# A change to a kernel

A Trainium2 kernel in Tile for eight cores. Each change is traced through the code before it is run; then its result is given, and at the end why.

## The inputs

From the reference program:

~~~python
D_MODEL = 1024
BATCH = 1
SEQ = 512
DEPTH = 1
HEAD_DIM = 64
NSA_HEADS = D_MODEL // 2 // HEAD_DIM
NSA_KV_GROUPS = 2
CMP_BLOCK = 32
CMP_STRIDE = 16
CMP_HIDDEN = 256
SEL_BLOCK = 64
SEL_TOPN = 16
NSA_WINDOW = 512
SWA_HEADS = D_MODEL // 2 // HEAD_DIM
SWA_KV_HEADS = 2
SWA_WINDOW = 128
REL_BUCKETS = 32
REL_MAX_DIST = 128
MEM_LEN = 256
XATTN_HEADS = 4
XATTN_HEAD_DIM = D_MODEL // XATTN_HEADS
D_FF = ((8 * D_MODEL // 3 + 127) // 128) * 128
NSA_WIDTH = NSA_HEADS * HEAD_DIM
NSA_KV_WIDTH = NSA_KV_GROUPS * HEAD_DIM
SWA_WIDTH = SWA_HEADS * HEAD_DIM
SWA_KV_WIDTH = SWA_KV_HEADS * HEAD_DIM
IN_WIDTH = NSA_WIDTH + 6 * NSA_KV_WIDTH + 3 * NSA_HEADS + SWA_WIDTH + 2 * SWA_KV_WIDTH + 2 * D_MODEL
Q_BLOCK = 128
EPS = 1e-6
NEG_INF = -1e30
FORCE = 1e4
kernel_name = 'hybrid_nsa_swa_sink_macaron_layer'
~~~

The reference program's inputs, by name, type and shape, before any split over the cores:

~~~text
x: bfloat16 [1, 512, 1024]
mem: bfloat16 [1, 256, 1024]
norm_ffn1: bfloat16 [1, 1024]
w1_gate: bfloat16 [1, 1024, 2816]
w1_up: bfloat16 [1, 1024, 2816]
w1_down: bfloat16 [1, 2816, 1024]
norm_mix: bfloat16 [1, 1024]
w_in: bfloat16 [1, 1024, 4120]
cmp_pe_k: bfloat16 [1, 32, 64]
cmp_w1_k: bfloat16 [1, 2048, 256]
cmp_w2_k: bfloat16 [1, 256, 64]
cmp_pe_v: bfloat16 [1, 32, 64]
cmp_w1_v: bfloat16 [1, 2048, 256]
cmp_w2_v: bfloat16 [1, 256, 64]
attn_sinks: bfloat16 [1, 8]
rel_bias: bfloat16 [32, 16]
w_up_a: bfloat16 [1, 512, 1024]
w_up_b: bfloat16 [1, 512, 1024]
w_out: bfloat16 [1, 1024, 1024]
norm_xattn: bfloat16 [1, 1024]
norm_mem: bfloat16 [1, 1024]
w_xq: bfloat16 [1, 1024, 1024]
w_xkv: bfloat16 [1, 1024, 2048]
w_xo: bfloat16 [1, 1024, 1024]
norm_ffn2: bfloat16 [1, 1024]
w2_gate: bfloat16 [1, 1024, 2816]
w2_up: bfloat16 [1, 1024, 2816]
w2_down: bfloat16 [1, 2816, 1024]
norm_final: bfloat16 [1024]
~~~

## The kernel

This version passes the check below. Parts that the changes do not touch are left out, as marked.

~~~python
import math
from contextlib import ExitStack
import numpy as np
import ml_dtypes
import concourse.bass as bass
from concourse import mybir
BF = mybir.dt.bfloat16
F32 = mybir.dt.float32
H = mybir.dt.float16
ACT = mybir.ActivationFunctionType
ALU = mybir.AluOpType
AX = mybir.AxisListType
GROUPS = [list(range(8))]
ALL = ("core_a", "core_b", "hbm")
D = 1024
EPS = 1e-6
NEG = -1e30
TABW = 1024
FS = 64.0
def input_shard_spec():
    return {
        "w1_gate": (None, None, ALL),
# ... lines 23 to 32 left out
def _bucket(d):
    d = np.maximum(d, 0)
    dm = np.maximum(d, 1).astype(np.float32)
    large = 16 + (np.log(dm / np.float32(16)) / np.float32(math.log(8.0)) * 16).astype(np.int32)
    large = np.minimum(large, 31)
    return np.where(d < 16, d, large)
# ... lines 39 to 54 left out
        for half in range(2):
# ... lines 56 to 58 left out
    for half in range(2):
# ... lines 60 to 62 left out
def kernel(tc, ins, outs, dbg=None):
    nc = tc.nc
    V, A, PE, G, SP = nc.vector, nc.scalar, nc.tensor, nc.gpsimd, nc.sync
# ... lines 66 to 69 left out
    W = {k: v[0] for k, v in ins.items() if len(v.shape) == 3}
    pid = nc.sync.partition_id()
    pidg = nc.gpsimd.partition_id()
    with ExitStack() as es:
        es.enter_context(tc.manual_schedule())
        sb = es.enter_context(tc.sbuf_pool(name="sb", bufs=1))
        wk = es.enter_context(tc.sbuf_pool(name="wk", bufs=2))
        dr = es.enter_context(tc.tile_pool(name="dr", bufs=1, space=bass.MemoryType.DRAM))
        pp = es.enter_context(tc.psum_pool(name="pp", bufs=6))
        pt = es.enter_context(tc.psum_pool(name="pt", bufs=2))
        def S(name, shape, dt=BF, tag=None, bufs=1):
            return sb.tile(shape, dt, name=name, tag=tag or name, bufs=bufs)
        def PS(shape, dt=F32):
            return pp.tile(shape, dt, name="ps", tag="ps")
        def PT(shape, dt=BF):
            return pt.tile(shape, dt, name="pst", tag="pst")
        def preload(f):
            A.preload_act_table(f)
        def fmaj(k):
            return W[k].rearrange("(k p) n -> p k n", p=128)
# ... lines 90 to 94 left out
        A.dma_start(out=rows1[:], in_=ins["norm_ffn1"][0].rearrange("(k p) -> k p", p=128))
        A.dma_start(out=cst[:, 0:128], in_=cst_d[:, 0:128])
        ident, idrev, rep, sel = cst[:, 0:128], cst[:, 128:256], cst[0:64, 256:512], cst[:, 512:536]
        def ffn_w(i, tag):
            t = S(f"wf{i}", [128, 8704], tag=tag)
            return (t[:, 0:2816].rearrange("p (k n) -> p k n", k=8), t[:, 2816:5632].rearrange("p (k n) -> p k n", k=8),
                    t[:, 5632:8704].rearrange("p (k n) -> p k n", k=3))
        def gu_load(i, wg, wu, h):
            for wt, k in ((wg, f"w{i}_gate"), (wu, f"w{i}_up")):
                SP.dma_start(out=wt[:, 4 * h:4 * h + 4, :], in_=fmaj(k)[:, 4 * h:4 * h + 4, :])
        def down_load(i, wd):
            SP.dma_start(out=wd[:, 0:2, :], in_=W[f"w{i}_down"][0:256, :].rearrange("(k p) n -> p k n", p=128))
            SP.dma_start(out=wd[0:96, 2, :], in_=W[f"w{i}_down"][256:352, :])
# ... lines 108 to 140 left out
        wAB = S("wAB", [128, 8, 1280], tag="r1")
        wC = S("wC", [128, 8, 792])
# ... lines 143 to 145 left out
        fence_d = dr.tile([1, 128], BF, name="fence_d")
        fence_h = dr.tile([1, 128], H, name="fence_h")
        nf = [0]
        def fence(ap):
            SP.dma_start(out=(fence_d if ap.dtype == BF else fence_h)[0:1, 8 * nf[0]:8 * nf[0] + 8], in_=ap)
            nf[0] += 1
# ... lines 152 to 165 left out
        sinkf = S("sinkf", [128, 2], F32)
        nsink = S("nsink", [128, 2], F32)
        kcS = S("kcS", [128, 2, 2, 64], H)
        def warm(n):
            ps = PT([128, 512], F32)
            for _ in range(n):
                PE.matmul(ps[:, 0:384], ident, cst[:, 0:384], start=True, stop=True)
# ... lines 173 to 175 left out
        for _ in range(8):
            PE.matmul(psz[:], wz[:, 0:128], wz[:], start=True, stop=True)
        def gcol(n):
            return gF[:, {3: 0, 1: 8, 2: 16, 4: 24, 5: 32}[n]:][:, 0:8]
        def sumsq(tiles, ss, t0):
            for t, xx in enumerate(tiles):
                junk = S(f"jk{nf[0]}{t0}{t}", [128, D], tag=f"jk{t % 2}")
                if t % 2 == 0:
                    A.activation(junk[:], xx, ACT.Square, accum_out=ss[:, t0 + t:t0 + t + 1])
                else:
                    V.scalar_tensor_tensor(junk[:], xx, 1.0, xx, ALU.mult, ALU.mult, accum_out=ss[:, t0 + t:t0 + t + 1])
        def rdiag(ss, n, nt):
            rt = S(f"rt{n}", [128, nt], F32)
            A.activation(rt[:], ss[:], ACT.Sqrt, bias=epst[:], scale=1.0 / D)
            rr = S(f"rr{n}", [128, nt], F32)
            V.reciprocal(rr[:], rt[:])
            dg = [wk.tile([128, 128], H, name=f"dg{t}", tag=f"dg{t}", bufs=1) for t in range(nt)]
            for t in range(nt):
                V.tensor_scalar(dg[t][:], ident, rr[:, t:t + 1], None, ALU.mult)
            return dg
# ... lines 196 to 201 left out
        NV = 5
        def xpose(a):
            for t in range(2):
                pv, pa = PS([128, NV, 128], BF), PS([128, 8 - NV, 128], BF)
                for ft in range(8):
                    PE.transpose((pv[:, ft, :] if ft < NV else pa[:, ft - NV, :]), xa[a][:, t, 128 * ft:128 * ft + 128], ident)
                hv = hT[a].rearrange("p k (r t q) -> p t k q r", r=4, t=2)[:, t]
                V.tensor_tensor(hv[:, 0:NV], pv[:].rearrange("p k (q r) -> p k q r", r=4),
                                g1F[:, 0:NV].unsqueeze(2).unsqueeze(3).to_broadcast([128, NV, 32, 4]), ALU.mult)
                for ft in range(NV, 8):
                    A.activation(hv[:, ft], pa[:, ft - NV, :].rearrange("p (q r) -> p q r", r=4), ACT.Copy, scale=g1F[:, ft:ft + 1])
        sizes = [128, 128, 96]
        act = [None, None]
        def gate_up(wg, wu, mov, ms, hooks=()):
            pg = {m: PS([128, 2, 256]) for m in ms}
            for k in range(8):
                if k >= 2 and k - 2 < len(hooks):
                    hooks[k - 2]()
                for m in ms:
                    for j, wt in enumerate((wg, wu)):
                        PE.matmul(pg[m][:sizes[m], j, :], wt[:, k, 128 * m:128 * m + sizes[m]], mov(k),
                                  start=(k == 0 and j == 0), stop=(k == 7), skip_group_check=True)
            return pg
        def silu(a, pg, ms, rb=None):
            zts, sgs = {}, {}
            for m in ms:
                z = sizes[m]
                sgs[m] = wk.tile([128, 256], H, name="sg", tag="sg", bufs=3)
                gate = pg[m][:z, 0, :]
                if rb is not None:
                    zts[m] = wk.tile([128, 2, 256], H, name="zt", tag="zt", bufs=3)
                    V.tensor_tensor(zts[m][:z].rearrange("p j (r i) -> p j r i", r=8), pg[m][:z].rearrange("p j (r i) -> p j r i", r=8),
                                    rb[:z].unsqueeze(1).to_broadcast([z, 2, 8, 32]), ALU.mult)
                    gate = zts[m][:z, 0, :]
                A.activation(sgs[m][:z], gate, ACT.Silu)
            for m in ms:
                z = sizes[m]
                up = pg[m][:z, 1, :] if rb is None else zts[m][:z, 1, :]
                V.scalar_tensor_tensor(act[a][:z, m, :], up, 0.5 / FS, sgs[m][:z], ALU.mult, ALU.mult)
        def down_mm(a, wd, fts):
            pss = [PS([128, 2, 256]) for _ in range(len(fts) // 2)]
            for ks in ((0, 1), (2,)):
                for n, ft in enumerate(fts):
                    for kk in ks:
                        PE.matmul(pss[n // 2][:, n % 2, :], wd[:sizes[kk], kk, 128 * ft:128 * ft + 128], act[a][:sizes[kk], kk, :],
                                  start=(kk == 0 and n % 2 == 0), stop=(kk == 2), skip_group_check=True)
            return pss
        def down_out(part, pss, fts):
            for n, ps in enumerate(pss):
                dst = part[:, :, fts[2 * n]:fts[2 * n] + 2, :].rearrange("p s f i -> p f s i")
                src = ps[:].rearrange("p f (s i) -> p f s i", s=8)
                if n % 2 == 0:
                    A.copy(dst, src)
                else:
                    V.tensor_copy(dst, src)
        def a2a(cc, recv, part, n):
            return cc.remote_dma_broadcast_einops(recv, part[:].rearrange("p s f i -> p s (f i)"),
                                                  remote_sem=cc.sems[n], rearrange="R p S f -> S p R f")
        def new_act(i):
            for a in range(2):
                act[a] = S(f"act{i}{a}", [128, 3, 256], H, tag=f"act{a}")
            return [S(f"part{i}_{a}", [128, 8, 8, 32], H, tag=f"part{a}") for a in range(2)]
        class norm:
            def __init__(self, n, xs, Wd):
                self.Wd = Wd
                gc = gcol(n)
                sq = wk.tile([128, 8, Wd], BF, name="sq", tag="sq", bufs=1)
                self.xg = wk.tile([128, 8, Wd], F32, name="xg", tag="xg", bufs=1)
                self.sq = sq
                for p in range(2):
                    A.activation(sq[:, 4 * p:4 * p + 4, :], xs[p], ACT.Square)
                for p in (1, 0):
                    sl = slice(4 * p, 4 * p + 4)
                    V.tensor_tensor(self.xg[:, sl, :], xs[p], gc[:, sl].unsqueeze(2).to_broadcast([128, 4, Wd]), ALU.mult)
            def mm(self):
                self.ps = PS([128, self.Wd])
                for k in range(8):
                    PE.matmul(self.ps[:], ones[:], self.sq[:, k, :], start=(k == 0), stop=(k == 7))
            def post(self, nxt, dsts):
                rt = wk.tile([128, self.Wd], F32, name="frt", tag="frt")
                A.activation(rt[:], self.ps[:], ACT.Sqrt, bias=epst[:], scale=1.0 / D)
                if nxt is not None:
                    preload(nxt)
                rr = wk.tile([128, self.Wd], F32, name="frr", tag="frr")
                V.reciprocal(rr[:], rt[:])
                for dst, fs, ts in dsts:
                    nf_, nt_ = fs.stop - fs.start, ts.stop - ts.start
                    V.tensor_tensor(dst, self.xg[:, fs, ts], rr[:, ts].unsqueeze(1).to_broadcast([128, nf_, nt_]), ALU.mult)
        def halves(t):
            return [t[:, 0:4, :], t[:, 4:8, :]]
        def rsum(recv, first=None):
            out = []
            for p in range(2):
                ps = PS([128, 4, 32])
                if first is not None:
                    for f4 in range(4):
                        ft = 4 * p + f4
                        PE.matmul(ps[:, f4, :], first[:, 128 * ft:128 * ft + 128], ident[0:32, 0:32],
                                  start=(f4 == 0), stop=False, skip_group_check=True)
                out.append(ps)
            for p in range(2):
                for r in range(8):
                    PE.matmul(out[p][:].rearrange("p f i -> p (f i)"), id32[:], recv[:, r, 128 * p:128 * p + 128],
                              start=(first is None and r == 0), stop=(r == 7), skip_group_check=True)
            return out
        tab = S("tab", [8, 2, TABW], tag="wxo")
        tabd = dr.tile([8, 2, TABW], BF, name="tabd")
        NK = [256, 512]
        KB0 = [0, 128]
# ... lines 311 to 327 left out
        def mid_tab(w, hh):
            ps = PT([8, 512], F32)
            PE.matmul(ps[:], relp[:, 8 * w:8 * w + 8],
                      onehot[:, w * TABW + 512 * hh:w * TABW + 512 * hh + 512], start=True, stop=True)
            V.tensor_copy(tab[:, w, 512 * hh:512 * hh + 512], ps[:])
        def bias_load():
            SP.dma_start(out=tabd[:], in_=tab[:])
            tap = tabd[:]
            for hd in range(4):
                SP.dma_start(out=bias_t[32 * hd:32 * hd + 32].rearrange("p g w n -> p (g w) n"),
                             in_=bass.AP(tap.tensor, tap.offset + hd * 4 * TABW, [[8, 32], [TABW, 4], [1, 512]]))
# ... lines 339 to 342 left out
        def stats(a):
            sumsq([xa[a][:, t, :] for t in range(2)], ss0, 2 * a)
        def stats0():
            stats(1)
            dgs.extend(rdiag(ss0, 0, 4))
            preload(ACT.Silu)
        def spread0():
            psr = PT([128, 4, 128], F32)
            for t in range(4):
                PE.matmul(psr[:, t, :], onesh[:], dgs[t][:], start=True, stop=True, skip_group_check=True)
            for a in range(2):
                V.tensor_copy(rrb[:, a, :].rearrange("p (r t q) -> p t q r", r=4, t=2),
                              psr[:, 2 * a:2 * a + 2, :].rearrange("p t (q r) -> p t q r", r=4))
# ... lines 356 to 361 left out
        silu(1, pg1, (0,), rrb[:, 1, :].rearrange("p (r i) -> p r i", r=8))
        rvt = S("recv1", [128, 2, 8, 256], H, tag="rv")
        ka = S("ka", [128, 2, 8, 160], H)
        va = S("va", [128, 4, 384], H)
        h2 = S("h2", [128, 2, 8, 32], H, tag="hh", bufs=2)
        x1 = S("x1", [128, 8, 64], F32, tag="xr", bufs=2)
        kmg = S("kmg", [128, 8, 128], H)
        cols = [(wAB, 512), (wAB, 640), (wAB, 768), (wAB, 1024), (wC, 536)]
        big = S("big", [128, 7168], H, tag="w2")
        hB = big[:, 0:4096].rearrange("p (a r f) -> p a r f", a=2, r=8)
        cB = big[:, 4096:6144].rearrange("p (r f) -> p r f", r=8)
        gall = big[:, 6144:7168].rearrange("p (r f) -> p r f", r=8)
        if True:
            es_c = ExitStack()
            cc = es_c.enter_context(tc.collective(replica_groups=GROUPS, shared_outs=[rvt[:], ka[:], va[:], big[:]], sems=10))
            inc = [None] * 10
            for fts in ((0, 1, 2, 3), (4, 5, 6, 7)):
                pss = down_mm(0, w1d, fts)
                down_out(part[0], pss, fts)
            inc[0] = a2a(cc, rvt[:, 0], part[0], 0)
            cc.wait_inc(cc.sems[0], inc[0], acquire=[rvt[:, 0]])
            fence(rvt[0:1, 0, 7, 0:8])
            for j in range(2):
# ... lines 385 to 391 left out
            bias_load()
            SP.dma_start(out=wC[:, 0:4, 0:536], in_=win[:, 0:4, 1280:1816])
            preload(ACT.Sqrt)
            def kvproj(a):
                psk = PS([128, 5, 32])
                for j, (wt, c0) in enumerate(cols):
                    for k in range(8):
                        PE.matmul(psk[:, j, :], wt[:, k, c0:c0 + 128], h2[:, a, k, :], start=(k == 0), stop=(k == 7))
                kown = wk.tile([128, 160], H, name="kown", tag="kown")
                V.tensor_copy(kown[:], psk[:].rearrange("p j i -> p (j i)"))
                inc[2 + 2 * a] = cc.remote_dma_broadcast_einops(ka[:, a], kown[:], remote_sem=cc.sems[2 + 2 * a], repeat="R p f -> S p R f")
                psv = PS([32, 384])
                for j, (wt, c0) in enumerate([(wAB, 896), (wAB, 1152), (wC, 664)]):
                    for k in range(8):
                        PE.matmul(psv[:, 128 * j:128 * j + 128], h2[:, a, k, :], wt[:, k, c0:c0 + 128], start=(k == 0), stop=(k == 7))
                vown = wk.tile([32, 384], H, name="vown", tag="vown")
                A.copy(vown[:], psv[:])
                inc[3 + 2 * a] = cc.remote_dma_broadcast_einops(va[:, 2 * a:2 * a + 2, :], vown[:], remote_sem=cc.sems[3 + 2 * a],
                                                                repeat="R (a i) c -> S (i R) a c", sizes={"i": 16, "a": 2})
            def h2dst(a):
                return [(h2[:, a, 4 * p:4 * p + 4, :], slice(4 * p, 4 * p + 4), slice(0, 32)) for p in range(2)]
            ps1 = rsum(rvt[:, 0], xo_own[:, 0, :])
            n0 = norm(1, [ps1[0][:], ps1[1][:]], 32)
# ... lines 415 to 421 left out
            down_out(part[1], pss, (4, 5, 6, 7))
            inc[1] = a2a(cc, rvt[:, 1], part[1], 1)
            cc.wait_inc(cc.sems[1], inc[1], acquire=[rvt[:, 1]])
            dg3 = rdiag(ss3, 3, 2)
            kvproj(0)
# ... lines 427 to 437 left out
            for hh in range(2):
                SP.dma_start(out=wAB[:, 4 * hh:4 * hh + 4, 0:512], in_=win[:, 4 * hh:4 * hh + 4, 0:512])
            kvo = S("kvo", [128, 512], H)
            psm = PS([128, 2, 256])
            for k in range(8):
                PE.matmul(psm[:, 0, :], wkv[:, k, 0, :], memT[:, k, :], start=(k == 0), stop=(k == 7))
# ... lines 444 to 446 left out
            for t in range(2):
                for k in range(8):
                    PE.matmul(psm[:, 1, 128 * t:128 * t + 128], memT[:, k, 128 * t:128 * t + 128], wkv[:, k, 1, :], start=(k == 0), stop=(k == 7))
            n1.post(ACT.Exp, h2dst(1))
            A.copy(kvo[:], psm[:].rearrange("p a n -> p (a n)"))
            for p in range(2):
                A.copy(x1[:, 4 * p:4 * p + 4, 32:64], ps1[p][:])
            for a in (0,):
                cc.wait_inc(cc.sems[2 + 2 * a], inc[2 + 2 * a], acquire=[ka[:, a]])
                cc.wait_inc(cc.sems[3 + 2 * a], inc[3 + 2 * a], acquire=[va[:, 2 * a:2 * a + 2, :]])
            V.tensor_copy(kmg[:].rearrange("p r (j i) -> p r j i", j=2)[:, :, :, 0:32], ka[:, 0, :, 0:64].rearrange("p r (j i) -> p r j i", j=2))
            kvproj(1)
            for a in range(2):
                inc[6 + a] = cc.remote_dma_broadcast_einops(hB[:, a], h2[:, a].rearrange("p f i -> p (f i)"), remote_sem=cc.sems[6 + a],
                                                            repeat="R p f -> S p R f")
            cc.wait_inc(cc.sems[4], inc[4], acquire=[ka[:, 1]])
            cc.wait_inc(cc.sems[5], inc[5], acquire=[va[:, 2:4, :]])
        qa = S("qa", [128, 2, 4, 32], H)
        qb = S("qb", [128, 2, 4, 32], H)
        def qproj(q, wt, c0):
            psq = PS([128, 4, 64])
            for m in range(4):
                for g in range(2):
                    for k in range(8):
                        PE.matmul(psq[64 * g:64 * g + 64, m, :], wt[:, k, c0 + 256 * g + 64 * m:c0 + 256 * g + 64 * m + 64], h2[:, :, k, :],
                                  start=(k == 0), stop=(k == 7))
            V.tensor_scalar(q[:], psq[:].rearrange("p m (a i) -> p a m i", a=2), 0.125, None, ALU.mult)
        cw1 = S("cw1", [128, 2, 2, 256], tag="xa1")
        cw2 = S("cw2", [128, 2, 2, 64])
        for j, k in enumerate("kv"):
            SP.dma_start(out=cw1[:, j], in_=W[f"cmp_w1_{k}"].rearrange("(m p) n -> p m n", p=128))
            SP.dma_start(out=cw2[:, j], in_=W[f"cmp_w2_{k}"].rearrange("(m p) n -> p m n", p=128))
        fence(ka[0:1, 1, 7, 0:8])
        wGs = S("wGs", [128, 8, 2, 128])
# ... lines 481 to 484 left out
        def pace(dst, src, probe):
            SP.dma_start(out=dst, in_=src)
            late.append(probe)
            if len(late) >= 2:
                fence(late[-2])
        wup = S("wup", [128, 2, 4, D], tag="r1")
# ... lines 491 to 496 left out
        for wt, k in ((wout, "w_out"), (wxq, "w_xq"), (wxo, "w_xo")):
# ... lines 498 to 502 left out
        down_load(2, w2d)
        def lin(wt, kk, src, mid=None):
            out = [PS([128, 4, 64]) for _ in range(2)]
            for k0 in range(0, kk, 4):
                if k0 and mid is not None:
                    mid()
                for m in range(8):
                    for k in range(k0, k0 + 4):
                        PE.matmul(out[m // 4][:, m % 4, :], wt[:, k, 128 * m:128 * m + 128], src[:, k, :],
                                  start=(k == 0 and m % 4 == 0), stop=(k == kk - 1), skip_group_check=True)
            return out
        oTa = S("oTa", [128, 4, 64], H)
        oTb = S("oTb", [128, 4, 64], H)
        kcT = S("kcT", [128, 31], H)
        vc = S("vc", [31, 2, 64], H)
        NMT = S("nmt", [128, 4, 4], F32)
        DEN = S("dent", [128, 4, 4], F32)
        SCT = S("sct", [128, 4, 4], F32)
        def kview(g, j, k0, k1):
            for h in range(2):
                i0, i1 = max(k0 // 8, 32 * h) - 32 * h, min(k1 // 8, 32 * h + 32) - 32 * h
                if i0 < i1:
                    yield 256 * h + 8 * i0 - k0, 8 * (i1 - i0), ka[64 * g:64 * g + 64, h, :, 32 * j + i0:32 * j + i1].rearrange("p r i -> p i r")
        def stage1(u):
# ... lines 527 to 539 left out
            P = wk.tile([128, 512], H, name="P", tag="P", bufs=3)
            A.activation(P[:, :n], ps[:, :n], ACT.Exp, bias=nm, accum_out=DEN[:, hg, br:br + 1])
            return P, n
        def stage2(u, P, n):
            nb = (n + 127) // 128
            w = min(n, 128)
            tp = PT([128, 4, 128], H)
            for b in range(nb):
                PE.transpose(tp[:w, b, :], P[:, 128 * b:128 * b + w], idh[:])
            pT = wk.tile([128, 4, 128], H, name="pT", tag="pT", bufs=3)
            if u[0] == 3:
                A.copy(pT[:w, :nb, :], tp[:w, :nb, :])
            else:
                V.tensor_copy(pT[:w, :nb, :], tp[:w, :nb, :])
            return pT, nb
        def stage3(u, pT, nb, oo):
            br, half, g = u
            for b in range(nb):
                if br == 0:
                    n = 15 if half == 0 else 31
                    PE.matmul(oo, pT[:n, b, :], vc[:n, g, :], start=True, stop=True, skip_group_check=True)
                else:
                    kb, c0 = {1: (0, 0), 2: (0, 128), 3: (KB0[half] // 128, 256)}[br]
                    PE.matmul(oo, pT[:, b, :], va[:, kb + b, c0 + 64 * g:c0 + 64 * g + 64], start=(b == 0), stop=(b == nb - 1),
                              skip_group_check=True)
        def finish(o16, half, g, oT):
            for par in range(2):
                PE.matmul(oT[64 * par:64 * par + 64, 2 * g:2 * g + 2, 32 * half:32 * half + 32], o16[:],
                          idh[:].rearrange("p (a b i) -> p b a i", a=2, b=2)[:, par], start=True, stop=True, skip_group_check=True)
        oo = [PS([128, 8, 64]) for _ in range(2)]
        pipe = []
        def push(u):
            pipe.append([u, stage1(u)])
            n = len(pipe)
            if n >= 3:
                pipe[n - 3].append(stage2(pipe[n - 3][0], *pipe[n - 3][1]))
            if n >= 4:
                out(pipe[n - 4])
        def out(e):
            br, half, g = e[0]
            stage3(e[0], *e[2], oo[half][:, 2 * br + g, :])
        def flush_begin():
            n = len(pipe)
            pipe[n - 2].append(stage2(pipe[n - 2][0], *pipe[n - 2][1]))
            out(pipe[n - 3])
            pipe[n - 1].append(stage2(pipe[n - 1][0], *pipe[n - 1][1]))
            return pipe[n - 2:]
        def flush_end(es_):
            for e in es_:
                out(e)
        def seg(half, br, g):
            return oo[half][:, 2 * br + g, :]
        qproj(qb, wC, 24)
# ... lines 593 to 610 left out
        gsh = S("gsh", [128, 8, 128], H, tag="part0")
        mkv = S("mkv", [128, 8, 512], H, tag="hT")
# ... lines 613 to 618 left out
        inc[8] = cc.remote_dma_broadcast_einops(cB, cpart[:].rearrange("p a n -> p (a n)"), remote_sem=cc.sems[8], repeat="R p f -> S p R f")
        gt = PS([128, 2, 24])
        for half in range(2):
            PE.matmul(gt[:, half, :], rep[:, 128 * half:128 * half + 128], gth[:], start=True, stop=True)
        push((2, 0, 0))
        gsel = S("gsel", [128, 2, 24], F32)
        for half in range(2):
            V.scalar_tensor_tensor(gsel[:, half, :], gt[:, half, :], 1.0, sel, ALU.add, ALU.mult)
        graw = S("graw", [128, 2, 6], F32)
        V.tensor_reduce(graw[:], gsel[:].rearrange("p a (b h) -> p a b h", h=4), AX.X, ALU.add)
        push((2, 0, 1))
        gates = S("gates", [128, 2, 3, 2], F32)
        V.tensor_scalar(gates[:], graw[:].rearrange("p a (b g) -> p a b g", g=2), 0.5, None, ALU.mult)
        for half in range(2):
            V.tensor_scalar(gates[:, half, 0, :], gates[:, half, 0, :], cval[:, half:half + 1], None, ALU.mult)
        push((3, 1, 0))
        for a in range(2):
            cc.wait_inc(cc.sems[6 + a], inc[6 + a], acquire=[hB[:, a]])
        def gate_half(j):
            psx = PS([128, 2, 8, 32])
            for k in range(8):
                PE.matmul(psx[:], wGs[:, k, j, :], hB[:, :, :, 32 * k:32 * k + 32], start=(k == 0), stop=(k == 7))
            A.activation(gsh[:, :, 64 * j:64 * j + 64].rearrange("p r (a i) -> p a r i", a=2), psx[:], ACT.Tanh, scale=0.5)
        push((3, 1, 1))
        gate_half(0)
        push((1, 1, 0))
        push((1, 1, 1))
        cc.wait_inc(cc.sems[8], inc[8], acquire=[cB])
        psh = PS([128, 4, 64])
        for r in range(8):
            PE.matmul(psh[:].rearrange("p a n -> p (a n)"), idh[:], cB[:, r, :], start=(r == 0), stop=(r == 7))
        push((2, 1, 0))
        pbias = S("pbias", [128, 4], F32)
        V.tensor_copy(pbias[:], psh[:, :, 62])
        hx = S("hx", [128, 4, 62], F32, tag="jk0")
        V.tensor_tensor(hx[:], psh[:, :, 0:62], pbias[:].unsqueeze(2).to_broadcast([128, 4, 62]), ALU.add)
        hu = S("hu", [128, 4, 62], F32, tag="jk1")
        V.tensor_tensor(hu[:], hx[:], hx[:], ALU.mult)
        V.tensor_scalar(hu[:], hu[:], 0.044715, 1.0, ALU.mult, ALU.add)
        V.tensor_tensor(hu[:], hu[:], hx[:], ALU.mult)
        hth = S("hth", [128, 4, 62], F32, tag="xown")
        A.activation(hth[:], hu[:], ACT.Tanh, scale=math.sqrt(2.0 / math.pi))
        hid = S("hid", [128, 4, 2, 31], H)
        V.scalar_tensor_tensor(hid[:].rearrange("p a g n -> p (a g n)"), hth[:].rearrange("p a n -> p (a n)"), 1.0,
                               hx[:].rearrange("p a n -> p (a n)"), ALU.add, ALU.mult)
        gate_half(1)
        inc[9] = cc.remote_dma_broadcast_einops(gall, gsh[:], remote_sem=cc.sems[9], rearrange="R p S f -> S p R f")
        cc.wait_inc(cc.sems[9], inc[9], acquire=[gall])
        es_c.close()
        with tc.collective(replica_groups=GROUPS, shared_outs=[mkv[:]], sems=1) as cc:
            i2 = cc.remote_dma_broadcast_einops(mkv[:], kvo[:], remote_sem=cc.sems[0], repeat="R p f -> S p R f")
            cc.wait_inc(cc.sems[0], i2, acquire=[mkv[:]])
        push((2, 1, 1))
        psc = PS([128, 31])
        for g in range(2):
            for ht in range(2):
                PE.matmul(psc[64 * g:64 * g + 64, :], cw2[:, 0, ht, :], hid[:, ht, g, :], start=(ht == 0), stop=(ht == 1))
        V.tensor_scalar(kcT[:], psc[:], 0.5, None, ALU.mult)
        psw = PS([31, 2, 64])
        for g in range(2):
            for ht in range(2):
                PE.matmul(psw[:, g, :], hid[:, 2 + ht, g, :], cw2[:, 1, ht, :], start=(ht == 0), stop=(ht == 1))
        V.tensor_scalar(vc[:], psw[:], 0.5, None, ALU.mult)
        psC = [PS([128, 2, 31]) for _ in range(2)]
        for half in range(2):
            n = 15 if half == 0 else 31
            b0 = 512 - NK[half] + 31
            for g in range(2):
                PE.matmul(psC[g][:, half, :n], idrev, bias[0][g][:, b0:b0 + 16 * (n - 1) + 1:16], start=True, stop=False, skip_group_check=True)
                PE.matmul(psC[g][:, half, :n], qa[64 * g:64 * g + 64, half].rearrange("p m i -> p (m i)"), kcT[64 * g:64 * g + 64, :n],
                          start=False, stop=True, skip_group_check=True)
        PC = wk.tile([128, 4, 32], H, name="PC", tag="PC", bufs=1)
        for half in range(2):
            n = 15 if half == 0 else 31
            for g in range(2):
                hg = 2 * half + g
                V.tensor_reduce(NMT[:, hg, 0:1], psC[g][:, half, :n], AX.X, ALU.max, negate=True)
                A.activation(PC[:, hg, :n], psC[g][:, half, :n], ACT.Exp, bias=NMT[:, hg, 0:1], accum_out=DEN[:, hg, 0:1])
        tail = flush_begin()
        es_in = S("es_in", [128, 2, 2], F32)
        V.tensor_tensor(es_in[:], NMT[:, :, 3].rearrange("p (a g) -> p a g", a=2), sinkf[:].unsqueeze(1).to_broadcast([128, 2, 2]), ALU.add)
        es_o = S("es_o", [128, 4], F32)
        A.activation(es_o[:], es_in[:].rearrange("p a g -> p (a g)"), ACT.Exp)
        V.tensor_tensor(SCT[:, :, 3], DEN[:, :, 3], es_o[:], ALU.add)
        V.reciprocal(SCT[:, :, 3], SCT[:, :, 3])
        o16s = [wk.tile([128, 64], H, name="o16", tag="o16", bufs=4) for _ in range(4)]
        for hg in range(4):
            V.tensor_scalar(o16s[hg][:], seg(hg // 2, 3, hg % 2), SCT[:, hg, 3:4], None, ALU.mult)
        flush_end(tail)
        oTBp = PS([128, 4, 64])
        for half in range(2):
            for g in range(2):
                finish(o16s[2 * half + g], half, g, oTBp)
        V.tensor_copy(oTb[:], oTBp[:])
        tpC = PT([128, 4, 128], H)
        pTC = wk.tile([32, 4, 128], H, name="pTC", tag="pTC", bufs=1)
        for half in range(2):
            n = 15 if half == 0 else 31
            for g in range(2):
                PE.transpose(tpC[:n, 2 * half + g, :], PC[:, 2 * half + g, :n], idh[:])
            V.tensor_copy(pTC[:n, 2 * half:2 * half + 2, :], tpC[:n, 2 * half:2 * half + 2, :])
        for half in range(2):
            n = 15 if half == 0 else 31
            for g in range(2):
                PE.matmul(seg(half, 0, g), pTC[:n, 2 * half + g, :], vc[:n, g, :], start=True, stop=True, skip_group_check=True)
        mg = [S(f"mg{j}", [128, 8, 64], H) for j in range(2)]
        psb = lin(wup[:, 1], 4, oTb)
        V.reciprocal(SCT[:, :, 1:3], DEN[:, :, 1:3])
        for half in range(2):
            V.tensor_tensor(SCT[:, 2 * half:2 * half + 2, 1:3], SCT[:, 2 * half:2 * half + 2, 1:3],
                            gates[:, half, 1:3].rearrange("p b g -> p g b"), ALU.mult)
        t1s = [wk.tile([128, 64], F32, name="t1", tag="t1", bufs=4) for _ in range(4)]
        t2s = [wk.tile([128, 64], F32, name="t2", tag="t2", bufs=4) for _ in range(4)]
        order = [(h, g) for h in range(2) for g in range(2)]
        def comb(half):
            for g in range(2):
                V.tensor_scalar(t1s[2 * half + g][:], seg(half, 1, g), SCT[:, 2 * half + g, 1:2], None, ALU.mult)
            for g in range(2):
                V.scalar_tensor_tensor(t2s[2 * half + g][:], seg(half, 2, g), SCT[:, 2 * half + g, 2:3], t1s[2 * half + g][:], ALU.mult, ALU.add)
        comb(0)
        comb(1)
        preload(ACT.Sqrt)
        V.reciprocal(SCT[:, :, 0:1], DEN[:, :, 0:1])
        for half in range(2):
            V.tensor_tensor(SCT[:, 2 * half:2 * half + 2, 0:1], SCT[:, 2 * half:2 * half + 2, 0:1],
                            gates[:, half, 0:1].rearrange("p b g -> p g b"), ALU.mult)
        oTAp = PS([128, 4, 64])
        for h, g in order:
            o16 = wk.tile([128, 64], H, name="o16", tag="o16", bufs=4)
            V.scalar_tensor_tensor(o16[:], seg(h, 0, g), SCT[:, 2 * h + g, 0:1], t2s[2 * h + g][:], ALU.mult, ALU.add)
            finish(o16, h, g, oTAp)
        warm(3)
        V.tensor_copy(oTa[:], oTAp[:])
        for p in range(2):
            sl = slice(4 * p, 4 * p + 4)
            V.scalar_tensor_tensor(mg[1][:, sl, :], gall[:, sl, 64:128], 1.0, psb[p][:], ALU.add, ALU.mult)
        psa = lin(wup[:, 0], 4, oTa)
        mrg = S("mrg", [128, 8, 64], H)
        for p in range(2):
            sl = slice(4 * p, 4 * p + 4)
            V.scalar_tensor_tensor(mg[0][:, sl, :], gall[:, sl, 0:64], 1.0, psa[p][:], ALU.add, ALU.mult)
            V.tensor_tensor(mrg[:, sl, :], mg[0][:, sl, :], mg[1][:, sl, :], ALU.add)
        ps = lin(wout, 8, mrg)
        x2 = S("x2", [128, 8, 64], F32, tag="xr", bufs=2)
        class stats:
            def __init__(self):
                self.sq = wk.tile([128, 8, 64], BF, name="sq", tag="sq", bufs=1)
            def square(self, p, src):
                A.activation(self.sq[:, 4 * p:4 * p + 4, :], src, ACT.Square)
            def mm(self):
                self.ps = PT([128, 64], F32)
                for k in range(8):
                    PE.matmul(self.ps[:], ones[:], self.sq[:, k, :], start=(k == 0), stop=(k == 7))
            def rr(self, f, bias, nxt):
                rt = wk.tile([128, 64], F32, name="frt", tag="frt")
                A.activation(rt[:], self.ps[:], ACT.Sqrt, bias=bias, scale=f / D)
                preload(nxt)
                rr = S(f"rrd{nf[0]}", [128, 64], F32, tag="rrd", bufs=2)
                nf[0] += 0
                V.reciprocal(rr[:], rt[:])
                return rr
        def addin(p, ps, res, dst, st, xg, gn, scale=None):
            sl = slice(4 * p, 4 * p + 4)
            if scale is None:
# ... lines 783 to 841 left out
        with tc.collective(replica_groups=GROUPS, shared_outs=[hA[:], rrA[:]], sems=3) as cc:
# ... lines 843 to 848 left out
            for p in range(2):
                cc.wait_inc(cc.sems[p], incs[p], acquire=[hA[:, p]])
            cc.wait_inc(cc.sems[2], ir, acquire=[rrA[:]])
        warm(14)
        part = new_act(2)
# ... lines 854 to 864 left out
        with tc.collective(replica_groups=GROUPS, shared_outs=[rv2[:], ya[0][:], ya[1][:]], sems=4) as cc:
            def tail1(a):
                ps = rsum(rv2[:, a])
                sq = wk.tile([128, 8, 32], BF, name="sq", tag="sq", bufs=1)
                for p in range(2):
                    sl = slice(4 * p, 4 * p + 4)
                    V.tensor_tensor(x4[:, sl, 32 * a:32 * a + 32], ps[p][:], x3[:, sl, 32 * a:32 * a + 32], ALU.add)
                    A.activation(sq[:, sl, :], x4[:, sl, 32 * a:32 * a + 32], ACT.Square)
                    V.tensor_tensor(y[:, a, sl, :], x4[:, sl, 32 * a:32 * a + 32], gcol(5)[:, sl].unsqueeze(2).to_broadcast([128, 4, 32]), ALU.mult)
                return sq
            def tail2(a, sq):
                ps = PS([32, 1])
                yps = [PT([32, 512], H) for _ in range(2)]
                for p in range(2):
                    for f4 in range(4):
                        PE.transpose(yps[p][:, 128 * f4:128 * f4 + 128], y[:, a, 4 * p + f4, :], idh[:])
                    for f4 in range(4):
                        k = 4 * p + f4
                        PE.matmul(ps[:], sq[:, k, :], ones[:, 0:1], start=(k == 0), stop=(k == 7))
                rt = wk.tile([32, 2], F32, name="yrt", tag="yrt")
                A.activation(rt[:, 0:1], ps[:], ACT.Sqrt, bias=epss[0:32, 1:2], scale=1.0 / (4096 * D))
                V.reciprocal(rt[:, 1:2], rt[:, 0:1])
                V.tensor_scalar(yt[a][:, 0:512], yps[0][:], rt[:, 1:2], None, ALU.mult)
                A.activation(yt[a][:, 512:1024], yps[1][:], ACT.Copy, scale=rt[:, 1:2])
                iy = cc.remote_dma_broadcast_einops(ya[a][:], yt[a][:], remote_sem=cc.sems[2 + a], repeat="R p f -> S p R f")
                cc.wait_inc(cc.sems[2 + a], iy, acquire=[ya[a][:]])
            def store(a):
                for q in range(2):
                    (SP, (SP, A)[a])[q].dma_start(out=ov[a, :, 4 * q:4 * q + 4, :], in_=ya[a][:, 4 * q:4 * q + 4, :])
# ... lines 894 to 896 left out
            ii = a2a(cc, rv2[:, 0], part[0], 0)
            cc.wait_inc(cc.sems[0], ii, acquire=[rv2[:, 0]])
            for m in (1, 2):
                pg = gate_up(w2g, w2u, mov2[1], (m,))
# ... lines 901 to 907 left out
            down_out(part[1], pss, (4, 5, 6, 7))
            ii = a2a(cc, rv2[:, 1], part[1], 1)
            cc.wait_inc(cc.sems[1], ii, acquire=[rv2[:, 1]])
            warm(8)
            sq1 = tail1(1)
            tail2(1, sq1)
        store(0)
        store(1)
        if dbg:
            for nme, t in dict(x1=x1, ka=ka, va=va, qa=qa, oTa=oTa, oTb=oTb, x2=x2, x3=x3, x4=x4, mkv=mkv,
                               kcT=kcT, vc=vc, gates=gates, ox=ox).items():
                dbg(nme, t)
~~~

## The check

Each version is built for the chip and then run in the instruction-level simulator with its race detector on. The run must end, and the outputs must be finite and agree with the reference within bounds. A version can fail by a data race, a semaphore race, a deadlock, NaN or inf, wrong values, a read of memory that it has not written, or a refusal by the build. The simulator fills memory that was never written with NaN and refuses most reads of bytes that still belong to an earlier tile. Tile gives a tile its slot at its first write; tiles of one tag take their slots in the order in which the code first writes them, while other ready work may be reordered; a deadlock over slots is found when the kernel is built. The race detector takes semaphore waits and drains, with what follows from them, as order. Queue order serves between TensorE's matmuls and transposes, except in the row-tile case below; on another engine it does not order a compute instruction's write after an earlier compute instruction's read, whatever the distance. It also counts as data races, when nothing orders them, two engines on one PSUM bank and 32-partition quadrant, reads included; two matmuls from different row tiles of one tiling mode into one bank and quadrant; and two Pool instructions in which different Q7 cores both read or both write the same 16 partitions, the cores being counted from each operand's start partition. A wait on an engine's compute instruction covers its earlier compute instructions. Most reads of SBUF or PSUM bytes last written under another tensor's name are refused, padding included.

## Change 1, to the kernel above

~~~diff
--- before.py
+++ after.py
@@ -362,7 +362,7 @@
         silu(1, pg1, (0,), rrb[:, 1, :].rearrange("p (r i) -> p r i", r=8))
         rvt = S("recv1", [128, 2, 8, 256], H, tag="rv")
         ka = S("ka", [128, 2, 8, 160], H)
-        va = S("va", [128, 4, 384], H)
+        va = S("va", [128, 2, 3, 2, 128], H)
         h2 = S("h2", [128, 2, 8, 32], H, tag="hh", bufs=2)
         x1 = S("x1", [128, 8, 64], F32, tag="xr", bufs=2)
         kmg = S("kmg", [128, 8, 128], H)
@@ -400,14 +400,16 @@
                 kown = wk.tile([128, 160], H, name="kown", tag="kown")
                 V.tensor_copy(kown[:], psk[:].rearrange("p j i -> p (j i)"))
                 inc[2 + 2 * a] = cc.remote_dma_broadcast_einops(ka[:, a], kown[:], remote_sem=cc.sems[2 + 2 * a], repeat="R p f -> S p R f")
-                psv = PS([32, 384])
-                for j, (wt, c0) in enumerate([(wAB, 896), (wAB, 1152), (wC, 664)]):
-                    for k in range(8):
-                        PE.matmul(psv[:, 128 * j:128 * j + 128], h2[:, a, k, :], wt[:, k, c0:c0 + 128], start=(k == 0), stop=(k == 7))
-                vown = wk.tile([32, 384], H, name="vown", tag="vown")
+                psv = PS([96, 128])
+                for k in range(8):
+                    for j, (wt, c0) in enumerate([(wAB, 896), (wAB, 1152), (wC, 664)]):
+                        PE.matmul(psv[32 * j:32 * j + 32, :], h2[:, a, k, :], wt[:, k, c0:c0 + 128], start=(k == 0), stop=(k == 7),
+                                  skip_group_check=True)
+                vown = wk.tile([96, 128], H, name="vown", tag="vown")
                 A.copy(vown[:], psv[:])
-                inc[3 + 2 * a] = cc.remote_dma_broadcast_einops(va[:, 2 * a:2 * a + 2, :], vown[:], remote_sem=cc.sems[3 + 2 * a],
-                                                                repeat="R (a i) c -> S (i R) a c", sizes={"i": 16, "a": 2})
+                inc[3 + 2 * a] = cc.remote_dma_broadcast_einops(va[:, a].rearrange("p t b c -> p (t b) c"), vown[:],
+                                                                remote_sem=cc.sems[3 + 2 * a],
+                                                                repeat="R (x i) c -> S (i R) x c", sizes={"i": 16, "x": 6})
             def h2dst(a):
                 return [(h2[:, a, 4 * p:4 * p + 4, :], slice(4 * p, 4 * p + 4), slice(0, 32)) for p in range(2)]
             ps1 = rsum(rvt[:, 0], xo_own[:, 0, :])
@@ -453,14 +455,14 @@
                 A.copy(x1[:, 4 * p:4 * p + 4, 32:64], ps1[p][:])
             for a in (0,):
                 cc.wait_inc(cc.sems[2 + 2 * a], inc[2 + 2 * a], acquire=[ka[:, a]])
-                cc.wait_inc(cc.sems[3 + 2 * a], inc[3 + 2 * a], acquire=[va[:, 2 * a:2 * a + 2, :]])
+                cc.wait_inc(cc.sems[3 + 2 * a], inc[3 + 2 * a], acquire=[va[:, a]])
             V.tensor_copy(kmg[:].rearrange("p r (j i) -> p r j i", j=2)[:, :, :, 0:32], ka[:, 0, :, 0:64].rearrange("p r (j i) -> p r j i", j=2))
             kvproj(1)
             for a in range(2):
                 inc[6 + a] = cc.remote_dma_broadcast_einops(hB[:, a], h2[:, a].rearrange("p f i -> p (f i)"), remote_sem=cc.sems[6 + a],
                                                             repeat="R p f -> S p R f")
             cc.wait_inc(cc.sems[4], inc[4], acquire=[ka[:, 1]])
-            cc.wait_inc(cc.sems[5], inc[5], acquire=[va[:, 2:4, :]])
+            cc.wait_inc(cc.sems[5], inc[5], acquire=[va[:, 1]])
         qa = S("qa", [128, 2, 4, 32], H)
         qb = S("qb", [128, 2, 4, 32], H)
         def qproj(q, wt, c0):
@@ -559,8 +561,8 @@
                     n = 15 if half == 0 else 31
                     PE.matmul(oo, pT[:n, b, :], vc[:n, g, :], start=True, stop=True, skip_group_check=True)
                 else:
-                    kb, c0 = {1: (0, 0), 2: (0, 128), 3: (KB0[half] // 128, 256)}[br]
-                    PE.matmul(oo, pT[:, b, :], va[:, kb + b, c0 + 64 * g:c0 + 64 * g + 64], start=(b == 0), stop=(b == nb - 1),
+                    kb = KB0[half] // 128 if br == 3 else 0
+                    PE.matmul(oo, pT[:, b, :], va[:, (kb + b) // 2, br - 1, (kb + b) % 2, 64 * g:64 * g + 64], start=(b == 0), stop=(b == nb - 1),
                               skip_group_check=True)
         def finish(o16, half, g, oT):
             for par in range(2):
@@ -634,19 +636,50 @@
         push((3, 1, 0))
         for a in range(2):
             cc.wait_inc(cc.sems[6 + a], inc[6 + a], acquire=[hB[:, a]])
-        def gate_half(j):
-            psx = PS([128, 2, 8, 32])
-            for k in range(8):
-                PE.matmul(psx[:], wGs[:, k, j, :], hB[:, :, :, 32 * k:32 * k + 32], start=(k == 0), stop=(k == 7))
-            A.activation(gsh[:, :, 64 * j:64 * j + 64].rearrange("p r (a i) -> p a r i", a=2), psx[:], ACT.Tanh, scale=0.5)
+        psx = {}
+        def gate_part(j, h):
+            if h == 0:
+                psx[j] = PS([128, 2, 8, 32])
+            for k in range(4 * h, 4 * h + 4):
+                PE.matmul(psx[j][:], wGs[:, k, j, :], hB[:, :, :, 32 * k:32 * k + 32], start=(k == 0), stop=(k == 7))
+            if h == 1:
+                A.activation(gsh[:, :, 64 * j:64 * j + 64].rearrange("p r (a i) -> p a r i", a=2), psx[j][:], ACT.Tanh, scale=0.5)
+        gate_part(0, 0)
         push((3, 1, 1))
-        gate_half(0)
+        gate_part(0, 1)
         push((1, 1, 0))
+        gate_part(1, 0)
         push((1, 1, 1))
+        es_in = S("es_in", [128, 2, 2], F32)
+        V.tensor_tensor(es_in[:], NMT[:, :, 3].rearrange("p (a g) -> p a g", a=2), sinkf[:].unsqueeze(1).to_broadcast([128, 2, 2]), ALU.add)
+        es_o = S("es_o", [128, 4], F32)
+        A.activation(es_o[:], es_in[:].rearrange("p a g -> p (a g)"), ACT.Exp)
+        V.reciprocal(SCT[:, 0:2, 1:3], DEN[:, 0:2, 1:3])
+        V.tensor_tensor(SCT[:, 0:2, 1:3], SCT[:, 0:2, 1:3], gates[:, 0, 1:3].rearrange("p b g -> p g b"), ALU.mult)
         cc.wait_inc(cc.sems[8], inc[8], acquire=[cB])
         psh = PS([128, 4, 64])
         for r in range(8):
             PE.matmul(psh[:].rearrange("p a n -> p (a n)"), idh[:], cB[:, r, :], start=(r == 0), stop=(r == 7))
+        V.tensor_tensor(SCT[:, :, 3], DEN[:, :, 3], es_o[:], ALU.add)
+        V.reciprocal(SCT[:, :, 3], SCT[:, :, 3])
+        o16s = [wk.tile([128, 64], H, name="o16", tag="o16", bufs=4) for _ in range(4)]
+        for hg in range(4):
+            V.tensor_scalar(o16s[hg][:], seg(hg // 2, 3, hg % 2), SCT[:, hg, 3:4], None, ALU.mult)
+        t1s = [wk.tile([128, 64], F32, name="t1", tag="t1", bufs=4) for _ in range(4)]
+        t2s = [wk.tile([128, 64], F32, name="t2", tag="t2", bufs=4) for _ in range(4)]
+        order = [(h, g) for h in range(2) for g in range(2)]
+        def comb(half):
+            for g in range(2):
+                V.tensor_scalar(t1s[2 * half + g][:], seg(half, 1, g), SCT[:, 2 * half + g, 1:2], None, ALU.mult)
+            for g in range(2):
+                V.scalar_tensor_tensor(t2s[2 * half + g][:], seg(half, 2, g), SCT[:, 2 * half + g, 2:3], t1s[2 * half + g][:], ALU.mult, ALU.add)
+        gate_part(1, 1)
+        inc[9] = cc.remote_dma_broadcast_einops(gall, gsh[:], remote_sem=cc.sems[9], rearrange="R p S f -> S p R f")
+        cc.wait_inc(cc.sems[9], inc[9], acquire=[gall])
+        es_c.close()
+        with tc.collective(replica_groups=GROUPS, shared_outs=[mkv[:]], sems=1) as cc:
+            i2 = cc.remote_dma_broadcast_einops(mkv[:], kvo[:], remote_sem=cc.sems[0], repeat="R p f -> S p R f")
+            cc.wait_inc(cc.sems[0], i2, acquire=[mkv[:]])
         push((2, 1, 0))
         pbias = S("pbias", [128, 4], F32)
         V.tensor_copy(pbias[:], psh[:, :, 62])
@@ -661,13 +694,11 @@
         hid = S("hid", [128, 4, 2, 31], H)
         V.scalar_tensor_tensor(hid[:].rearrange("p a g n -> p (a g n)"), hth[:].rearrange("p a n -> p (a n)"), 1.0,
                                hx[:].rearrange("p a n -> p (a n)"), ALU.add, ALU.mult)
-        gate_half(1)
-        inc[9] = cc.remote_dma_broadcast_einops(gall, gsh[:], remote_sem=cc.sems[9], rearrange="R p S f -> S p R f")
-        cc.wait_inc(cc.sems[9], inc[9], acquire=[gall])
-        es_c.close()
-        with tc.collective(replica_groups=GROUPS, shared_outs=[mkv[:]], sems=1) as cc:
-            i2 = cc.remote_dma_broadcast_einops(mkv[:], kvo[:], remote_sem=cc.sems[0], repeat="R p f -> S p R f")
-            cc.wait_inc(cc.sems[0], i2, acquire=[mkv[:]])
+        oTBp = PS([128, 4, 64])
+        for half in range(2):
+            for g in range(2):
+                finish(o16s[2 * half + g], half, g, oTBp)
+        V.tensor_copy(oTb[:], oTBp[:])
         push((2, 1, 1))
         psc = PS([128, 31])
         for g in range(2):
@@ -679,6 +710,7 @@
             for ht in range(2):
                 PE.matmul(psw[:, g, :], hid[:, 2 + ht, g, :], cw2[:, 1, ht, :], start=(ht == 0), stop=(ht == 1))
         V.tensor_scalar(vc[:], psw[:], 0.5, None, ALU.mult)
+        comb(0)
         psC = [PS([128, 2, 31]) for _ in range(2)]
         for half in range(2):
             n = 15 if half == 0 else 31
@@ -695,21 +727,11 @@
                 V.tensor_reduce(NMT[:, hg, 0:1], psC[g][:, half, :n], AX.X, ALU.max, negate=True)
                 A.activation(PC[:, hg, :n], psC[g][:, half, :n], ACT.Exp, bias=NMT[:, hg, 0:1], accum_out=DEN[:, hg, 0:1])
         tail = flush_begin()
-        es_in = S("es_in", [128, 2, 2], F32)
-        V.tensor_tensor(es_in[:], NMT[:, :, 3].rearrange("p (a g) -> p a g", a=2), sinkf[:].unsqueeze(1).to_broadcast([128, 2, 2]), ALU.add)
-        es_o = S("es_o", [128, 4], F32)
-        A.activation(es_o[:], es_in[:].rearrange("p a g -> p (a g)"), ACT.Exp)
-        V.tensor_tensor(SCT[:, :, 3], DEN[:, :, 3], es_o[:], ALU.add)
-        V.reciprocal(SCT[:, :, 3], SCT[:, :, 3])
-        o16s = [wk.tile([128, 64], H, name="o16", tag="o16", bufs=4) for _ in range(4)]
-        for hg in range(4):
-            V.tensor_scalar(o16s[hg][:], seg(hg // 2, 3, hg % 2), SCT[:, hg, 3:4], None, ALU.mult)
+        mg = [S(f"mg{j}", [128, 8, 64], H) for j in range(2)]
+        psb = lin(wup[:, 1], 4, oTb)
         flush_end(tail)
-        oTBp = PS([128, 4, 64])
-        for half in range(2):
-            for g in range(2):
-                finish(o16s[2 * half + g], half, g, oTBp)
-        V.tensor_copy(oTb[:], oTBp[:])
+        V.reciprocal(SCT[:, 2:4, 1:3], DEN[:, 2:4, 1:3])
+        V.tensor_tensor(SCT[:, 2:4, 1:3], SCT[:, 2:4, 1:3], gates[:, 1, 1:3].rearrange("p b g -> p g b"), ALU.mult)
         tpC = PT([128, 4, 128], H)
         pTC = wk.tile([32, 4, 128], H, name="pTC", tag="pTC", bufs=1)
         for half in range(2):
@@ -721,27 +743,12 @@
             n = 15 if half == 0 else 31
             for g in range(2):
                 PE.matmul(seg(half, 0, g), pTC[:n, 2 * half + g, :], vc[:n, g, :], start=True, stop=True, skip_group_check=True)
-        mg = [S(f"mg{j}", [128, 8, 64], H) for j in range(2)]
-        psb = lin(wup[:, 1], 4, oTb)
-        V.reciprocal(SCT[:, :, 1:3], DEN[:, :, 1:3])
-        for half in range(2):
-            V.tensor_tensor(SCT[:, 2 * half:2 * half + 2, 1:3], SCT[:, 2 * half:2 * half + 2, 1:3],
-                            gates[:, half, 1:3].rearrange("p b g -> p g b"), ALU.mult)
-        t1s = [wk.tile([128, 64], F32, name="t1", tag="t1", bufs=4) for _ in range(4)]
-        t2s = [wk.tile([128, 64], F32, name="t2", tag="t2", bufs=4) for _ in range(4)]
-        order = [(h, g) for h in range(2) for g in range(2)]
-        def comb(half):
-            for g in range(2):
-                V.tensor_scalar(t1s[2 * half + g][:], seg(half, 1, g), SCT[:, 2 * half + g, 1:2], None, ALU.mult)
-            for g in range(2):
-                V.scalar_tensor_tensor(t2s[2 * half + g][:], seg(half, 2, g), SCT[:, 2 * half + g, 2:3], t1s[2 * half + g][:], ALU.mult, ALU.add)
-        comb(0)
         comb(1)
         preload(ACT.Sqrt)
-        V.reciprocal(SCT[:, :, 0:1], DEN[:, :, 0:1])
-        for half in range(2):
-            V.tensor_tensor(SCT[:, 2 * half:2 * half + 2, 0:1], SCT[:, 2 * half:2 * half + 2, 0:1],
-                            gates[:, half, 0:1].rearrange("p b g -> p g b"), ALU.mult)
+        V.reciprocal(SCT[:, 0:2, 0:1], DEN[:, 0:2, 0:1])
+        V.tensor_tensor(SCT[:, 0:2, 0:1], SCT[:, 0:2, 0:1], gates[:, 0, 0:1].rearrange("p b g -> p g b"), ALU.mult)
+        V.reciprocal(SCT[:, 2:4, 0:1], DEN[:, 2:4, 0:1])
+        V.tensor_tensor(SCT[:, 2:4, 0:1], SCT[:, 2:4, 0:1], gates[:, 1, 0:1].rearrange("p b g -> p g b"), ALU.mult)
         oTAp = PS([128, 4, 64])
         for h, g in order:
             o16 = wk.tile([128, 64], H, name="o16", tag="o16", bufs=4)
@@ -886,6 +893,7 @@
                 V.reciprocal(rt[:, 1:2], rt[:, 0:1])
                 V.tensor_scalar(yt[a][:, 0:512], yps[0][:], rt[:, 1:2], None, ALU.mult)
                 A.activation(yt[a][:, 512:1024], yps[1][:], ACT.Copy, scale=rt[:, 1:2])
+            def gather(a):
                 iy = cc.remote_dma_broadcast_einops(ya[a][:], yt[a][:], remote_sem=cc.sems[2 + a], repeat="R p f -> S p R f")
                 cc.wait_inc(cc.sems[2 + a], iy, acquire=[ya[a][:]])
             def store(a):
@@ -908,9 +916,11 @@
             down_out(part[1], pss, (4, 5, 6, 7))
             ii = a2a(cc, rv2[:, 1], part[1], 1)
             cc.wait_inc(cc.sems[1], ii, acquire=[rv2[:, 1]])
+            gather(0)
             warm(8)
             sq1 = tail1(1)
             tail2(1, sq1)
+            gather(1)
         store(0)
         store(1)
         if dbg:
~~~

### Trace

1. The hunks, in order.
   - `va` goes from `[128, 4, 384]` to `[128, 2, 3, 2, 128]` (same 1536 fp16 elements).
   - `kvproj`: `psv` `[32, 384]` becomes `[96, 128]`, with j as a 32-partition column tile and k outermost; `vown` becomes `[96, 128]`; the broadcast pattern changes on sems 3 and 5.
   - The two `acquire` views of `va` change.
   - `stage3` indexes the 5-D `va`.
   - `gate_half` becomes `gate_part(j, h)`, with `psx` (tag "ps") held across pushes. The es_in/es_o, SCT, o16s, t1s/t2s and `comb` definitions move up. inc[9], `es_c.close()` and the mkv collective move before `push((2, 1, 0))`.
   - `oTBp`/`finish`/`oTb` move before `push((2, 1, 1))`, and `comb(0)` goes before `psC`.
   - After `flush_begin`, the es_in block leaves; `mg`/`psb` come before `flush_end`, and half 1's SCT comes after it.
   - SCT column 0 is split by half.
   - `tail2` loses its gather; `gather(0)` and `gather(1)` are called later.

2. `va` layout. Row 32j+s of `vown` holds token s of projection j. With `(x i)`, i=16 and x=6, row 32j+s gives x = 2j + s//16 and i = s%16. The destination `p (t b) c` has index 2t+b, so t=j and b=s//16, at partition i*8+R. Before, `(a i)` gave block 2a+b, partition i*8+R, column 128j+c. For old block K the new place is (K//2, t, K%2), which is what `(kb + b) // 2, br - 1, (kb + b) % 2` computes. First trip, br 1, b=0: (0,0,0). Middle, br 2, b=2: (1,1,0). Half 1 of br 3: kb = 128//128 = 1, so b=0 gives (0,2,1) and b=2 gives (1,2,1). Column 64g stays inside 128. The layout agrees.

3. `psv` accumulation. Is the start of one j able to clear another j's partial sum? At k=0, j=0,1,2 each issue `start=True` into quadrants 0, 1 and 2 of one bank. The Trainium skill's PSUM page limits a `first_mm` clear to the bank times the quadrants written, so each clears only its own. For k=1..7 each quadrant accumulates. All three use 128 contraction rows, so they share a row tile and differ by column tile, which that page allows in one bank. `A.copy(vown[:], psv[:])` reads all 96 written rows. Closed.

4. Acquires. `va[:, 0]` on sem 3 and `va[:, 1]` on sem 5 cover exactly the halves that the broadcasts with a=0 and a=1 write. The counts and semaphores are unchanged.

5. `gate_part`. hB is acquired by the two waits on sems 6 and 7 before `gate_part(0, 0)`. Matmuls k=0..3 then 4..7 go to one `psx[j]` bank; start falls at k=0 and stop at k=7, and the pushes between go to other tiles. Slots: `oo` holds 2 of 6; `psx[1]`, `psh` and a stage-1 tile at most make 5. `gate_part(1, 1)` frees `psx[1]` before `push((2, 1, 0))`. The Tanh for j=0 and j=1 fills all of gsh before inc[9] sends it. No cycle appears.

6. The moved es_in. It reads `NMT[:, :, 3]`, that is br 3 for both halves and both g. Units (3,1,0) and (3,1,1) have been through stage 1 by then. The half-0 units (3,0,*) and (1,0,*) must be pushed in lines 593 to 610, which are left out. `DEN[:, hg, br]` is likewise written by the Exp in `stage1`. The early reciprocal takes only half 0 of br 1 and 2, and (2,0,0) and (2,0,1) are pushed above it. The statistics are available.

7. The moved o16s do not read only statistics: `V.tensor_scalar(o16s[hg][:], seg(hg // 2, 3, hg % 2), ...)` reads `oo[half][:, 6 + g, :]`. Has stage 3 put all four there? `push` appends, does stage 2 on `pipe[n - 3]`, then `out(pipe[n - 4])`. A unit therefore reaches stage 3 in the third push after its own.
   - (3,1,0): followed by (3,1,1), (1,1,0), (1,1,1). It is output in `push((1, 1, 1))`, before the o16s.
   - (3,1,1): followed by (1,1,0), (1,1,1), (2,1,0). It is output in `push((2, 1, 0))`.

   The count from the end of the pipe does not depend on how many units the left-out lines push. In numbers, with four earlier units, (3,1,1) has index 7; `push((1, 1, 1))` has n=10 and outputs index 6; `push((2, 1, 0))` has n=11 and outputs index 7.

8. The diff places the four o16 instructions after `psh` and before `push((2, 1, 0))`. At hg=3 the source is `seg(1, 3, 1)` = `oo[1][:, 7, :]`, bytes 1792 to 2047 of that bank on all 128 partitions. Its only printed writer is `stage3(e[0], *e[2], oo[half][:, 2 * br + g, :])` for (3,1,1), which comes later in the code. Could Tile order the read after that write? Dependencies follow code order, so the later matmul becomes a write after this read, not its producer. Could another unit have filled those columns? Index 7 belongs to br 3, g 1 alone, and the half-0 unit writes `oo[0]`. So the VectorE read meets columns that this tile never wrote. Earlier "ps" tiles may have owned the bank; either way the bytes are unwritten or still another tile's.

9. Before the change the o16 block came after `tail = flush_begin()`, when every br 3 unit had been output; the move lost that. If an unseen line had filled `oo[1]`, the result would instead be a wrong head output in `oTb`; no printed line does so.

10. Remaining places. `comb(0)` needs segments of (1,0,*) and (2,0,*): (2,0,1) is output three pushes on, in `push((1, 1, 0))`, so it is ready. `comb(1)` follows `flush_end(tail)`, which outputs the last two units, and half 1's SCT is computed between. `finish(o16s...)` follows the o16s, and `oTb` precedes `lin(wup[:, 1], 4, oTb)`. `psC` is read before `psb` is written, so two slots can be released for it. The split SCT column 0 covers rows 0:2 and 2:4 with the matching gates.

11. `gather(0)` comes after the wait on sem 1 and inside the collective; `gather(1)` follows `tail2(1, sq1)`. The call of `tail2(0, ...)` is in lines left out. Both `ya` waits precede the stores.

12. Weighing. The layout change and the gate split hold by steps 2 to 5. The one fault is certain on every schedule: o16s[3] reads `seg(1, 3, 1)` one push before its stage 3. The forecast is a refused read of PSUM that its tile has not yet written.

Verdict before the run: it reads memory that it has not written, or goes out of bounds (chance of passing: 3 in 100).

### Result

The version read memory that it had not written, or went out of bounds.

~~~text
concourse.bass_interp.WorkerFailure: Worker process crashed during simulation: 2 (exit code 1), 3 (exit code 1), 4 (exit code 1), 5 (exit code 1), 6 (exit code 1), 7 (exit code 1), 8 (exit code 1)
Worker 2 raised RuntimeError: Attempt to read data for psum tensor ps_919 (id: 52) accessed memory that's potentially conflicting with
- ps_433 (line 83, id: 21)
(The other workers' errors are in this exception's `raised`, and on stderr.)
~~~

## Trying a fix

Steps 7 and 8 found this fault. The message fits them: `ps_919` (id 52) is likely `oo[1]`, and `ps_433` (id 21) the bank's earlier owner. A repair has to put the read of `seg(1, 3, 1)` after `push((2, 1, 0))`, still before `finish`.

~~~diff
--- before.py
+++ after.py
@@ -664,6 +664,4 @@
         V.reciprocal(SCT[:, :, 3], SCT[:, :, 3])
         o16s = [wk.tile([128, 64], H, name="o16", tag="o16", bufs=4) for _ in range(4)]
-        for hg in range(4):
-            V.tensor_scalar(o16s[hg][:], seg(hg // 2, 3, hg % 2), SCT[:, hg, 3:4], None, ALU.mult)
         t1s = [wk.tile([128, 64], F32, name="t1", tag="t1", bufs=4) for _ in range(4)]
         t2s = [wk.tile([128, 64], F32, name="t2", tag="t2", bufs=4) for _ in range(4)]
@@ -682,4 +680,6 @@
             cc.wait_inc(cc.sems[0], i2, acquire=[mkv[:]])
         push((2, 1, 0))
+        for hg in range(4):
+            V.tensor_scalar(o16s[hg][:], seg(hg // 2, 3, hg % 2), SCT[:, hg, 3:4], None, ALU.mult)
         pbias = S("pbias", [128, 4], F32)
         V.tensor_copy(pbias[:], psh[:, :, 62])
~~~

`push((2, 1, 0))` issues stage 3 of (3,1,1), so all four br 3 segments are written when the moved loop reads them, and `finish` still follows the loop. The move adds no tile and keeps the order of first writes within tag "o16". `comb(0)` and `comb(1)` already follow their writers. What remains is a second fault that the crash hid, in the earlier collective, the column-tiled `psv` or the moved `gather` calls; their traced steps found none. Chance of passing: 85 in 100.

The patched version passed the check.

The pass confirms that the four o16 reads are sound once they follow `push((2, 1, 0))`. The patched version was not run on a chip. The patch cures the fault. It gives up the early issue of the three reads whose inputs were already output; a move of hg = 3 alone would do, untested. `SCT[:, :, 3]` keeps its early place. For the half-0 segments the try rests on left-out lines, in which (3,0,*) and (1,0,*) must be pushed.

## Why change 1 failed

The deciding rule is the check's: most reads of bytes that still belong to an earlier tile are refused, this VectorE read among them. Dependencies follow code order, so a matmul that comes later in the code cannot supply the value.

Before the change, `tail = flush_begin()` stood ahead of the o16 block, and by then every br 3 unit had been output.

A chip would be harmed: the PSUM page says data stay until overwritten, so head group 1 of the second half would take stale values into `oTb` (not run).

The trace in hindsight. The forecast was right, by the true cause. Steps 7 and 8 decided it, and both hold.

The result settles step 8's doubt between unwritten bytes and another tile's: another tile's. The patched version keeps the `va` layout, the three-quadrant `psv` and the split gate, which supports steps 2 to 5. Step 6 rests on left-out pushes, and on `stage1`, partly left out. Step 11 rests on the unseen call of `tail2(0, ...)`.

To carry over. When a reader of a software pipeline's output is moved earlier, count the pushes between the last unit it needs and its new place, and compare with the pipeline's output delay.
